# Start-up constants of the spatial branch: bias row loading and broadcast, split staging buffers, and placement of the row-sum work

A Trainium2 kernel in raw Bass for eight cores, reviewed for correctness before it was run.

## The reference

~~~python
import jax, jax.numpy as jnp
from jax import lax
import numpy as np
D_MODEL = 1024
BATCH = 8
SEQ = 8192
DEPTH = 2
CHUNK = 64
GMLP_BLOCK = 128
A_HEADS = 4
A_HEAD_DIM = 128
D_A = A_HEADS * A_HEAD_DIM
B_GROUPS = 4
D_B = 512
CONV_WIDTH = 3
D_FF = 2816
N_BRANCH = 2
D_IN = 2 * D_A + 3 * D_B + N_BRANCH * D_MODEL
RMS_EPS = 1e-6
LN_EPS = 1e-5
kernel_name = "hybrid_gmlp_shortconv_gated_encoder"
def rms_norm(x, g):
    xf = x.astype(jnp.float32)
    y = xf * lax.rsqrt(jnp.mean(xf * xf, axis=-1, keepdims=True) + RMS_EPS)
    return (y * g.astype(jnp.float32)).astype(x.dtype)
def layer_norm(x, g, b):
    xf = x.astype(jnp.float32)
    mu = jnp.mean(xf, axis=-1, keepdims=True)
    var = jnp.mean(jnp.square(xf - mu), axis=-1, keepdims=True)
    y = (xf - mu) * lax.rsqrt(var + LN_EPS)
    return (y * g.astype(jnp.float32) + b.astype(jnp.float32)).astype(x.dtype)
def causal_dwconv(x, w):
    k, c = w.shape
    return lax.conv_general_dilated(
        x, w[:, None, :].astype(x.dtype), window_strides=(1,), padding=[(k - 1, 0)],
        dimension_numbers=("NWC", "WIO", "NWC"), feature_group_count=c)
def spatial_mask():
    idx = jnp.arange(GMLP_BLOCK) // CHUNK
    return idx[None, :] <= idx[:, None]
def gmlp_branch(u, v, ln_g, ln_b, w_s, b_s, mask):
    bsz, s, _ = u.shape
    u = jax.nn.gelu(u)
    v = layer_norm(jax.nn.gelu(v), ln_g, ln_b)
    vb = v.reshape(bsz, s // GMLP_BLOCK, GMLP_BLOCK, A_HEADS, A_HEAD_DIM)
    w_m = jnp.where(mask[None], w_s, jnp.zeros((), w_s.dtype))
    f = jnp.einsum("hij,bnjhd->bnihd", w_m, vb) + b_s.T[None, None, :, :, None]
    return u * f.reshape(bsz, s, D_A)
def setup_inputs(seed: int = 0) -> dict:
    key = jax.random.key(seed)
    ks = jax.random.split(key, 20)
    n = jax.random.normal
    f32 = jnp.float32
    return {
        "x": n(ks[0], (BATCH, SEQ, D_MODEL), f32),
        "norm1_g": 1.0 + 0.02 * n(ks[1], (DEPTH, D_MODEL), f32),
        "w_in": n(ks[2], (DEPTH, D_MODEL, D_IN), f32) * D_MODEL ** -0.5,
        "b_gate": 0.02 * n(ks[3], (DEPTH, N_BRANCH * D_MODEL), f32),
        "gmlp_ln_g": 1.0 + 0.02 * n(ks[4], (DEPTH, D_A), f32),
        "gmlp_ln_b": 0.02 * n(ks[5], (DEPTH, D_A), f32),
        "w_spatial": n(ks[6], (DEPTH, A_HEADS, GMLP_BLOCK, GMLP_BLOCK), f32) * (0.5 * GMLP_BLOCK ** -0.5),
        "b_spatial": 1.0 + 0.02 * n(ks[7], (DEPTH, A_HEADS, GMLP_BLOCK), f32),
        "w_shortconv": n(ks[8], (DEPTH, CONV_WIDTH, D_B), f32) * CONV_WIDTH ** -0.5,
        "w_branch": n(ks[9], (DEPTH, N_BRANCH, D_A, D_MODEL), f32) * D_A ** -0.5,
        "w_out": n(ks[10], (DEPTH, D_MODEL, D_MODEL), f32) * D_MODEL ** -0.5,
        "norm2_g": 1.0 + 0.02 * n(ks[11], (DEPTH, D_MODEL), f32),
        "w_ffn_up": n(ks[12], (DEPTH, D_MODEL, 2 * D_FF), f32) * D_MODEL ** -0.5,
        "w_ffn_conv": n(ks[13], (DEPTH, CONV_WIDTH, D_FF), f32) * CONV_WIDTH ** -0.5,
        "b_ffn_conv": 0.02 * n(ks[14], (DEPTH, D_FF), f32),
        "w_ffn_down": n(ks[15], (DEPTH, D_FF, D_MODEL), f32) * D_FF ** -0.5,
        "final_g": 1.0 + 0.02 * n(ks[16], (D_MODEL,), f32),
    }
def reference(x, norm1_g, w_in, b_gate, gmlp_ln_g, gmlp_ln_b, w_spatial, b_spatial,
              w_shortconv, w_branch, w_out, norm2_g, w_ffn_up, w_ffn_conv, b_ffn_conv,
              w_ffn_down, final_g):
    mask = spatial_mask()
    cuts = [D_A, 2 * D_A, 2 * D_A + D_B, 2 * D_A + 2 * D_B, 2 * D_A + 3 * D_B,
            2 * D_A + 3 * D_B + D_MODEL]
    for l in range(DEPTH):
        h = rms_norm(x, norm1_g[l])
        z = h @ w_in[l]
        u, v, bg, cg, hb, ga, gb = jnp.split(z, cuts, axis=-1)
        y_a = gmlp_branch(u, v, gmlp_ln_g[l], gmlp_ln_b[l], w_spatial[l], b_spatial[l], mask)
        y_b = bg * causal_dwconv(cg * hb, w_shortconv[l])
        g_a = jax.nn.sigmoid(ga + b_gate[l, :D_MODEL])
        g_b = jax.nn.sigmoid(gb + b_gate[l, D_MODEL:])
        merged = g_a * (y_a @ w_branch[l, 0]) + g_b * (y_b @ w_branch[l, 1])
        x = x + merged @ w_out[l]
        h = rms_norm(x, norm2_g[l])
        up = h @ w_ffn_up[l]
        gate, val = up[..., :D_FF], up[..., D_FF:]
        gate = causal_dwconv(gate, w_ffn_conv[l]) + b_ffn_conv[l]
        x = x + (jax.nn.silu(gate) * val) @ w_ffn_down[l]
    return rms_norm(x, final_g)
~~~

## The kernel before

This version passed the check below.

Parts that the change does not touch are left out, as marked.

~~~python
import contextlib
import numpy as np
import concourse.bass as bass
import concourse.mybir as mybir
from concourse.bass_utils import run_bass_kernel_spmd
F32 = mybir.dt.float32
BF16 = mybir.dt.bfloat16
AF = mybir.ActivationFunctionType
ALU = mybir.AluOpType
D = 1024
DA = 512
DFF = 2816
DIN = 4608
DEPTH = 2
T = 512
NCH = 8
NFF = 22
NSCR = 5
NSQ = 2
NDN = 4
RMS_EPS = 1e-6
LN_EPS = 1e-5
LS = 140
O_N1G, O_BG, O_LNG, O_WSC, O_N2G, O_WFC, O_BFC, O_LNB = 0, 8, 24, 28, 40, 48, 114, 136
O_FG = 2 * LS
NS = O_FG + 8
A_NAMES = ["U", "V"] + ["C%d" % c for c in range(4)] + \
          ["M%d" % c for c in range(8)] + ["WO0", "WO1"]
A_SIZE = [{"U": 4096, "V": 4096, "C": 3072, "M": 3072, "W": 4096}[n[0]] for n in A_NAMES]
A_OFF = [sum(A_SIZE[:i]) for i in range(len(A_NAMES))]
A_TOT = sum(A_SIZE)
NUP = 11
UP_SZ = 4096
U_TOT = NUP * UP_SZ
DN_SZ = NFF * 128
D_TOT = NCH * DN_SZ
# ... lines 37 to 48 left out
class Prog:
    ENGS = ("pe", "act", "dve", "pool", "sp")
# ... lines 51 to 61 left out
    def aliases(self, b):
        if b.alias is None:
            b.alias = [a for a in self.placed if a is not b and a.lo < b.hi and b.lo < a.hi]
        return b.alias
    def add(self, eng, fn, rd=(), wr=(), dma=None):
        op = Op()
        op.eng = eng
# ... lines 69 to 118 left out
    def emit(self, block, sems):
# ... lines 120 to 125 left out
        def run(e, eng):
            waited = {}
            for op in self.q[e]:
# ... lines 129 to 139 left out
                if op.dma is not None:
                    ins.then_inc(sems[op.dma], 16)
                elif op.need:
                    ins.then_inc(sems[e], 1)
# ... lines 144 to 153 left out
        def _(v):
            run("dve", v)
        @block.gpsimd
        def _(g):
            run("pool", g)
        @block.sync
        def _(sp):
            run("sp", sp)
class Ring:
    def __init__(self, items):
        self.items = items
        self.i = 0
    def get(self):
        b, ap = self.items[self.i % len(self.items)]
        self.i += 1
        return b, ap
def build(S):
    NT = S // T
    nc = bass.Bass("TRN2", target_bir_lowering=False)
    P = Prog()
    x_d = nc.dram_tensor("x", [NT, 128, NCH * T], F32, kind="ExternalInput")
    o_d = nc.dram_tensor("out", [NT, 128, NCH * T], F32, kind="ExternalOutput")
    wa_d = nc.dram_tensor("w_mix", [DEPTH, 128, A_TOT], F32, kind="ExternalInput")
    wu_d = nc.dram_tensor("w_up", [DEPTH, 128, U_TOT], F32, kind="ExternalInput")
    wd_d = nc.dram_tensor("w_down", [DEPTH, 128, D_TOT], F32, kind="ExternalInput")
    sm_d = nc.dram_tensor("smalls", [128, NS], F32, kind="ExternalInput")
    wmt_d = nc.dram_tensor("wmt", [128, DEPTH * 4 * 128], F32, kind="ExternalInput")
    bsr_d = nc.dram_tensor("bsr", [1, DEPTH * DA], F32, kind="ExternalInput")
    dn_d = nc.dram_tensor("dnscratch", [DEPTH, NCH, 128, DN_SZ], BF16)
    xm_d = [nc.dram_tensor("xmid%d" % i, [NT, 128, NCH * T], F32) for i in range(3)]
    with contextlib.ExitStack() as es:
        arena = es.enter_context(nc.sbuf_tensor("arena", [128, 53208], F32))
        base = nc.sbuf_base - 53208 * 4
        cur = {"o": 0}
        def at(name, shape, dt, off):
            return nc.alloc_sbuf_tensor_at(name, [128] + list(shape), dt, offset=base + off)
        def take(name, shape, dt, nb, n=1):
            off = cur["o"]
            cur["o"] += -(-nb // 32) * 32
            return at(name, shape, dt, off), off
        Z = 106496 + 36896
        wA = at("wA", [A_TOT], BF16, 0)
        wU = at("wU", [U_TOT], BF16, 0)
        wD = at("wD", [NDN, DN_SZ], BF16, U_TOT * 2)
        o = A_TOT * 2
        vns = at("vns", [4, T], BF16, o)
        V_OFF = o
        yas = at("yas", [4, T], BF16, o)
        YA_OFF = o
        o += 4096
        ybs = at("ybs", [4, T], BF16, o)
        YB_OFF = o
        o += 4096
        gu = at("gu", [4, T], F32, o)
        mgs = at("mgs", [NCH, T], BF16, o)
        GU_OFF = o
        o += 8192
        gv = at("gv", [4, T], F32, o)
        GV_OFF = o
        o += 8192
        hs1 = at("hs1", [NCH, T], BF16, o)
        HS1_OFF = o
        o += 8192
        PB_ST = (T + 2) * 4
        pbs = at("pbs", [2, T + 2], F32, o)
        PB_OFF = o
        o += 2 * PB_ST
        assert o <= Z, (o, Z)
        o = (U_TOT + NDN * DN_SZ) * 2
        acts = at("acts", [NFF, T], BF16, o)
        AC_OFF = o
        o += NFF * T * 2
        gbs = at("gbs", [3, T + 2], F32, o)
        GB_OFF = o
        o += 3 * PB_ST
        Z = max(Z, o)
        cur["o"] = Z
        xs, X_OFF = take("xs", [2, NCH, T], F32, 2 * NCH * T * 4)
        hs0, HS0_OFF = take("hs0", [NCH, T], BF16, NCH * T * 2)
        scr, SC_OFF = take("scr", [NSCR, T], F32, NSCR * T * 4)
        sqs, SQ_OFF = take("sqs", [NSQ, T], BF16, NSQ * T * 2)
        sqf, SQF_OFF = take("sqf", [2, T], F32, 2 * T * 4)
        sqa, SQA_OFF = take("sqa", [T], F32, T * 4)
        rstd_sb, RS_OFF = take("rstd_sb", [T], F32, T * 4)
        sm, _ = take("sm", [NS], F32, NS * 4)
        wmt_b, _ = take("wmt_b", [DEPTH * 4, 128], BF16, DEPTH * 4 * 256)
        cst, _ = take("cst", [DEPTH * 4, 128], F32, DEPTH * 4 * 512)
        ones_b, _ = take("ones_b", [128], BF16, 256)
        halo_b, _ = take("halo_b", [4, 2], F32, 32)
        halo_g, _ = take("halo_g", [NFF, 2], F32, NFF * 8)
        stats, _ = take("stats", [4, 6], F32, 96)
        mv, _ = take("mv", [4, 2], F32, 32)
        sd4, _ = take("sd4", [4], F32, 16)
        rs4, _ = take("rs4", [4], F32, 16)
        nm4, _ = take("nm4", [4], F32, 16)
        assert cur["o"] <= 53208 * 4, cur["o"]
        wm_f = at("wm_f", [DEPTH * 4, 128], F32, X_OFF + 16384)
        bs_bc = at("bs_bc", [DEPTH * 4, 128], F32, X_OFF + 16384 + 4096)
        ones_f = at("ones_f", [128], F32, X_OFF + 16384 + 8192)
        psb = [es.enter_context(nc.psum_tensor("ps%d" % i, [128, T], F32)) for i in range(8)]
        NW = 8
        sem_names = ["pe", "act", "dve", "pool"] + ["d_m%d" % i for i in range(3)] + \
                    ["d_w%d" % i for i in range(NW)] + ["d_n%d" % i for i in range(NDN)] + \
                    ["d_x%d%d" % (b, h) for b in range(2) for h in range(NCH)] + \
                    ["d_s%d%d" % (b, q) for b in range(2) for q in range(4)]
        sems = {n: es.enter_context(nc.semaphore(n)) for n in sem_names}
        block = es.enter_context(nc.Block())
        cnt = {"w": 0}
        B_const = P.buf("const")
        B_cst = P.buf("cst")
        B_x = [[P.buf("x%d_%d" % (b, c), X_OFF + b * 16384 + c * 2048, X_OFF + b * 16384 + (c + 1) * 2048)
                for c in range(NCH)] for b in range(2)]
        B_stg = P.buf("stg", X_OFF + 16384, X_OFF + 16384 + 8704)
        B_hs = [[P.buf("h%d_%d" % (j, c), off + c * 1024, off + (c + 1) * 1024) for c in range(NCH)]
                for j, off in ((0, HS0_OFF), (1, HS1_OFF))]
        hs = [hs0, hs1]
        B_gu = [P.buf("gu%d" % c, GU_OFF + c * 2048, GU_OFF + (c + 1) * 2048) for c in range(4)]
        B_gv = [P.buf("gv%d" % c, GV_OFF + c * 2048, GV_OFF + (c + 1) * 2048) for c in range(4)]
        B_mg = [P.buf("mg%d" % c, GU_OFF + c * 1024, GU_OFF + (c + 1) * 1024) for c in range(NCH)]
        B_vn = [P.buf("vn%d" % c, V_OFF + c * 1024, V_OFF + (c + 1) * 1024) for c in range(4)]
        B_ya = [P.buf("ya%d" % c, YA_OFF + c * 1024, YA_OFF + (c + 1) * 1024) for c in range(4)]
        B_yb = [P.buf("yb%d" % c, YB_OFF + c * 1024, YB_OFF + (c + 1) * 1024) for c in range(4)]
        B_act = [P.buf("ac%d" % c, AC_OFF + c * 1024, AC_OFF + (c + 1) * 1024) for c in range(NFF)]
        B_wa = [P.buf("wa%d" % i, 2 * A_OFF[i], 2 * (A_OFF[i] + A_SIZE[i])) for i in range(len(A_NAMES))]
        B_wu = [P.buf("wu%d" % i, 2 * i * UP_SZ, 2 * (i + 1) * UP_SZ) for i in range(NUP)]
        B_wd = [P.buf("wd%d" % i, 2 * (U_TOT + i * DN_SZ), 2 * (U_TOT + (i + 1) * DN_SZ)) for i in range(NDN)]
        B_wt = [P.buf("wt%d" % i, 2 * i * DN_SZ, 2 * (i + 1) * DN_SZ) for i in range(NDN)]
        LB = X_OFF + ((4 * NT - 1) % 2) * 16384
        B_xh = [[P.buf("xh%d_%d" % (c, h), LB + c * 2048 + h * 1024, LB + c * 2048 + (h + 1) * 1024)
                 for h in range(2)] for c in range(NCH)]
        B_dnd = [[P.buf("dnd%d_%d" % (l, c)) for c in range(NCH)] for l in range(DEPTH)]
        B_xm = [[[P.buf("xm%d_%d_%d" % (i, n, q)) for q in range(4)] for n in range(NT)] for i in range(3)]
        B_halo_b = [P.buf("hb%d" % i) for i in range(4)]
        B_halo_g = [P.buf("hg%d" % i) for i in range(NFF)]
        B_st = P.buf("stats")
        B_rstd = P.buf("rstd", RS_OFF, RS_OFF + T * 4)
        B_rsh = [P.buf("rsh%d" % h, RS_OFF + h * T * 2, RS_OFF + (h + 1) * T * 2) for h in range(2)]
        B_ssh = [P.buf("ssh%d" % h) for h in range(2)]
        R_ps = Ring([(P.buf("ps%d" % i), psb[i]) for i in range(7)])
        B_ss = P.buf("ss")
        ps_ss = psb[7]
        R_scr = Ring([(P.buf("scr%d" % i), scr[:, i, :]) for i in range(NSCR)])
        R_sqf = Ring([(P.buf("sqf%d" % i), sqf[:, i, :]) for i in range(2)])
        B_sqa = P.buf("sqa")
        R_sq = Ring([(P.buf("sq%d" % i), sqs[:, i, :]) for i in range(NSQ)])
        def two(nm, t, off, n):
            return Ring([((P.buf("%s%d" % (nm, i), off + i * PB_ST + 8, off + (i + 1) * PB_ST),
                           P.buf("%sh%d" % (nm, i), off + i * PB_ST, off + i * PB_ST + 8)), t[:, i, :])
                         for i in range(n)])
        R_pb = two("pb", pbs, PB_OFF, 2)
        R_gb = two("gb", gbs, GB_OFF, 3)
        def smc(col):
            return sm[:, col:col + 1]
        def mm(out_ap, lhsT, rhs, start, stop, rd, wr):
            P.add("pe", lambda e: e.matmul(out_ap, lhsT=lhsT, rhs=rhs, start=start, stop=stop), rd=rd, wr=wr)
        def act_fn(out_ap, in_ap, func, rd, wr, scale=None, bias=None):
            kw = {}
            if scale is not None:
                kw["scale"] = scale
            if bias is not None:
                kw["bias"] = bias
            P.add("act", lambda e: e.activation(out=out_ap, in_=in_ap, func=func, **kw), rd=rd, wr=wr)
        def stt(out_ap, in0, scalar, in1, op0, op1, rd, wr):
            P.add("dve", lambda e: e.scalar_tensor_tensor(out=out_ap, in0=in0, scalar=scalar, in1=in1,
                                                          op0=op0, op1=op1), rd=rd, wr=wr)
        def tt(out_ap, in0, in1, op, rd, wr, eng="dve"):
            P.add(eng, lambda e: e.tensor_tensor(out=out_ap, in0=in0, in1=in1, op=op), rd=rd, wr=wr)
        def cp(out_ap, in_ap, rd, wr):
            P.add("dve", lambda e: e.tensor_copy(out=out_ap, in_=in_ap), rd=rd, wr=wr)
        def dma(eng, out_ap, in_ap, sem, rd, wr):
            P.add(eng, lambda e: e.dma_start(out=out_ap, in_=in_ap), rd=rd, wr=wr, dma=sem)
        PH = [("A", 0), ("F", 0), ("A", 1), ("F", 1)]
        NG = 4 * NT
        def wdma(out_ap, in_ap, wr, rd=()):
            dma("pool", out_ap, in_ap, "d_w%d" % (cnt["w"] % NW), rd, wr)
            cnt["w"] += 1
        def load_wA(l, i, rd=()):
            wdma(wA[:, A_OFF[i]:A_OFF[i] + A_SIZE[i]], wa_d.ap()[l, :, A_OFF[i]:A_OFF[i] + A_SIZE[i]], [B_wa[i]], rd)
        def load_wU(l, i):
            wdma(wU[:, i * UP_SZ:(i + 1) * UP_SZ], wu_d.ap()[l, :, i * UP_SZ:(i + 1) * UP_SZ], [B_wu[i]])
        def cast_wD(l, c, rd):
            wdma(dn_d.ap()[l, c, :, :], wd_d.ap()[l, :, c * DN_SZ:(c + 1) * DN_SZ], [B_dnd[l][c]], rd)
        def src_tile(ph, n):
            if ph == 0:
                return x_d, None
            return xm_d[ph - 1], B_xm[ph - 1][n]
        def load_x(g, parts=2, only=None, extra=()):
# ... lines 341 to 344 left out
            for h in range(parts):
# ... lines 346 to 348 left out
                rd = list(extra) + ([] if bufs is None else bufs[c0 // 2:(c0 + w + 1) // 2])
                dma("sp", xs[:, b, c0:c0 + w, :].rearrange("p c t -> p (c t)"),
                    d.ap()[n, :, c0 * T:(c0 + w) * T], "d_x%d%d" % (b, h), rd, B_x[b][c0:c0 + w])
        def store_x(g, q):
            ph, n = g // NT, g % NT
# ... lines 354 to 356 left out
            else:
                d, wr = xm_d[ph], [B_xm[ph][n][q]]
            dma("sp", d.ap()[n, :, 2 * q * T:2 * (q + 1) * T],
                xs[:, b, 2 * q:2 * q + 2, :].rearrange("p c t -> p (c t)"), "d_s%d%d" % (b, q),
                B_x[b][2 * q:2 * q + 2], wr)
        nst = {"n": 0, "pend": [], "add": None}
        def norm_sq(g, c, direct=False):
            b = g % 2
            if direct:
                qb, qap = R_sq.get()
                act_fn(qap, xs[:, b, c, :], AF.Square, rd=[B_x[b][c]], wr=[qb])
                nst["pend"].append((qb, qap))
                return
            if c == 0:
# ... lines 371 to 426 left out
        def stage_OUT(g):
            wbs = [aw("WO0"), aw("WO1")]
            for c in range(NCH):
# ... lines 430 to 432 left out
                for k in range(NCH):
                    mm(pap[:], wA[:, wo + k * 512 + cc * 128: wo + k * 512 + (cc + 1) * 128], mgs[:, k, :],
                       k == 0, k == NCH - 1, rd=[wb, B_mg[k]], wr=[pb_])
                residual(g, c, pb_, pap)
                if c % 2 == 1:
                    store_x(g, c // 2)
        def stage_V(g):
            j = hsel(g)
            wb, wo = aw("V")
            for b in range(4):
                pb_, pap = R_ps.get()
                for k in range(NCH):
                    mm(pap[:], hs[j][:, k, b * 128:(b + 1) * 128], wA[:, wo + k * 512: wo + (k + 1) * 512],
                       k == 0, k == NCH - 1, rd=[wb, B_hs[j][k]], wr=[pb_])
                act_fn(gv[:, b, :], pap[:], AF.Gelu_apprx_tanh, rd=[pb_], wr=[B_gv[b]])
                P.add("dve", lambda e, b=b: e.bn_stats(out=stats[:, b, :], in_=gv[:, b, :]),
                      rd=[B_gv[b]], wr=[B_st])
                P.add("dve", lambda e, b=b: e.bn_aggr(out=mv[:, b, :], in_=stats[:, b, :]),
                      rd=[B_st], wr=[B_st])
        def ln_finalize():
            act_fn(sd4[:], mv[:, :, 1], AF.Sqrt, rd=[B_st], wr=[B_st], bias=LN_EPS)
            P.add("dve", lambda e: e.reciprocal(out=rs4[:], in_=sd4[:]), rd=[B_st], wr=[B_st])
            stt(nm4[:], mv[:, :, 0], -1.0, rs4[:], ALU.mult, ALU.mult, rd=[B_st], wr=[B_st])
            for b in range(4):
                act_fn(vns[:, b, :], gv[:, b, :], AF.Identity, rd=[B_gv[b], B_st], wr=[B_vn[b]],
                       scale=rs4[:, b:b + 1], bias=nm4[:, b:b + 1])
        def spatial(l):
            so = l * LS
            ps = []
            for hd in range(4):
                pb_, pap = R_ps.get()
                for b in range(4):
                    mm(pap[:, b * 128:(b + 1) * 128], vns[:, b, hd * 128:(hd + 1) * 128],
                       wmt_b[:, l * 4 + hd, :], True, True, rd=[B_vn[b], B_cst], wr=[pb_])
                ps.append((pb_, pap))
            for hd, (pb_, pap) in enumerate(ps):
                p3 = pap[:].rearrange("p (b i) -> p b i", b=4)
                cb = cst[:, l * 4 + hd, :].unsqueeze(1).broadcast_to([128, 4, 128])
                stt(p3, p3, smc(so + O_LNG + hd), cb, ALU.mult, ALU.add, rd=[pb_, B_const, B_cst], wr=[pb_])
                tt(yas[:, hd, :], pap[:], gu[:, hd, :], ALU.mult, rd=[pb_, B_gu[hd]], wr=[B_ya[hd]])
        def conv_chunk(g, l, c):
            so = l * LS
            j = hsel(g)
            pbB, papB = R_ps.get()
            pbC, papC = R_ps.get()
            pbH, papH = R_ps.get()
            wb_, wo_ = aw("C%d" % c)
            for i, (pb_, pap_) in enumerate(((pbC, papC), (pbH, papH), (pbB, papB))):
                for k in range(NCH):
                    o_ = wo_ + i * 1024 + k * 128
                    mm(pap_[:], wA[:, o_:o_ + 128], hs[j][:, k, :],
                       k == 0, k == NCH - 1, rd=[wb_, B_hs[j][k]], wr=[pb_])
            csb, csap = R_scr.get()
            act_fn(csap, papC[:], AF.Copy, rd=[pbC], wr=[csb])
            (qb, qh), qap = R_pb.get()
            hb = B_halo_b[c]
            cp(qap[:, 0:2], halo_b[:, c, :], [hb], [qh])
            tt(qap[:, 2:T + 2], csap, papH[:], ALU.mult, rd=[csb, pbH], wr=[qb])
            act_fn(halo_b[:, c, :], qap[:, T:T + 2], AF.Copy, rd=[qb], wr=[hb])
            ab, aap = R_scr.get()
            act_fn(aap, qap[:, 2:T + 2], AF.Copy, rd=[qb, B_const], wr=[ab], scale=smc(so + O_WSC + 8 + c))
            stt(aap, qap[:, 1:T + 1], smc(so + O_WSC + 4 + c), aap, ALU.mult, ALU.add,
                rd=[qb, qh, ab, B_const], wr=[ab])
            stt(aap, qap[:, 0:T], smc(so + O_WSC + c), aap, ALU.mult, ALU.add,
                rd=[qb, qh, ab, B_const], wr=[ab])
            tt(ybs[:, c, :], aap, papB[:], ALU.mult, rd=[ab, pbB], wr=[B_yb[c]])
        def last_sums():
            norm_sum(1, True)
            norm_rstd()
        def gates_mm(g, l, c, between=None):
            so = l * LS
            j = hsel(g)
            w_, wo_ = aw("M%d" % c)
            res = []
            for (o_, bc) in ((wo_, 0), (wo_ + 1024, 8)):
                pb_, pap = R_ps.get()
                for k in range(NCH):
                    mm(pap[:], wA[:, o_ + k * 128: o_ + (k + 1) * 128], hs[j][:, k, :],
                       k == 0, k == NCH - 1, rd=[w_, B_hs[j][k]], wr=[pb_])
                if between is not None and bc == 0:
                    between()
                sb_, sap = R_scr.get()
                act_fn(sap, pap[:], AF.Sigmoid, rd=[pb_, B_const], wr=[sb_], bias=smc(so + O_BG + bc + c))
                res.append((sb_, sap))
            return res
        def branch_mm(c, sg):
            w_, wo_ = aw("M%d" % c)
            ps = []
            for (o_, ys, By) in ((wo_ + 2048, yas, B_ya), (wo_ + 2560, ybs, B_yb)):
                pb_, pap = R_ps.get()
                for k in range(4):
                    mm(pap[:], wA[:, o_ + k * 128: o_ + (k + 1) * 128], ys[:, k, :],
                       k == 0, k == 3, rd=[w_, By[k]], wr=[pb_])
                ps.append((pb_, pap))
            for (sb_, sap), (pb_, pap) in zip(sg, ps):
                tt(sap, sap, pap[:], ALU.mult, rd=[sb_, pb_], wr=[sb_])
            tt(mgs[:, c, :], sg[0][1], sg[1][1], ALU.add, rd=[sg[0][0], sg[1][0]], wr=[B_mg[c]])
        def tile_A(g):
            k, l = PH[g // NT]
            n = g % NT
            nxt = g + 1
            if g == 0:
                stage_U(g)
                init_consts()
                stage_V(g)
                load_x(nxt, extra=[B_gv[1]])
                ln_finalize()
            else:
                stage_V(g)
                ln_finalize()
                if n > 0:
                    stage_OUT(g - 1)
                load_x(nxt)
                stage_U(g)
                if n > 0:
                    spatial(l)
            for c in range(4):
                conv_chunk(g, l, c)
                if c == 0 and n == 0:
                    spatial(l)
            sq_at = {-1: (0, 1, 2), 0: (3, 4, 5), 1: (6, 7)}
            apply_at = {4: (0, 1), 5: (2, 3, 4), 6: (5, 6, 7)}
            sg = gates_mm(g, l, 0)
            for q in sq_at[-1]:
                norm_sq(nxt, q)
            for c in range(NCH):
                if c == 2:
                    norm_add(True)
                nsg = gates_mm(g, l, c + 1, last_sums if c == 3 else None) if c + 1 < NCH else None
                for a in apply_at.get(c, ()):
                    norm_apply(nxt, a)
                branch_mm(c, sg)
                for q in sq_at.get(c, ()):
                    norm_sq(nxt, q)
                sg = nsg
            if n == NT - 1:
                stage_OUT(g)
        def tile_F(g):
            k, l = PH[g // NT]
            so = l * LS
            n = g % NT
            nxt = g + 1 if g + 1 < NG else None
            last = g // NT == 3
            tail = nxt is None
            j = hsel(g)
            st8 = {}
            def s1(c):
                i, jj = c // 2, c % 2
                wb_, wo_ = B_wu[i], i * UP_SZ
                pg, apg = R_ps.get()
                pv, apv = R_ps.get()
                for (pb_, ap_, off) in ((pg, apg, 0), (pv, apv, 256)):
                    for kk in range(NCH):
                        mm(ap_[:], wU[:, wo_ + kk * 512 + off + jj * 128: wo_ + kk * 512 + off + (jj + 1) * 128],
                           hs[j][:, kk, :], kk == 0, kk == NCH - 1, rd=[wb_, B_hs[j][kk]], wr=[pb_])
                (gb_, gh_), gap = R_gb.get()
# ... lines 589 to 592 left out
                ab, aap = R_scr.get()
                act_fn(aap, apg[:], AF.Identity, rd=[pg, B_const], wr=[ab],
                       scale=smc(so + O_WFC + 2 * NFF + c), bias=smc(so + O_BFC + c))
                st8[c] = (gb_, gh_, gap, ab, aap, pv, apv)
            def s2(c):
                gb_, gh_, gap, ab, aap, pv, apv = st8[c]
                stt(aap, gap[:, 1:T + 1], smc(so + O_WFC + NFF + c), aap, ALU.mult, ALU.add,
                    rd=[gb_, gh_, ab, B_const], wr=[ab])
                stt(aap, gap[:, 0:T], smc(so + O_WFC + c), aap, ALU.mult, ALU.add,
                    rd=[gb_, gh_, ab, B_const], wr=[ab])
                act_fn(aap, aap, AF.Silu, rd=[ab], wr=[ab])
            def s3(c):
                gb_, gh_, gap, ab, aap, pv, apv = st8[c]
                tt(acts[:, c, :], aap, apv[:], ALU.mult, rd=[ab, pv], wr=[B_act[c]])
                del st8[c]
            for it in range(NFF + 2):
                if it < NFF:
                    s1(it)
                    fin = last and n > 0
                    if fin:
                        if it == 0:
                            norm_add(True)
                            norm_sum(1, True)
                        if it == 1:
                            rstd_sqrt()
# ... lines 618 to 623 left out
                    if nxt is not None:
# ... lines 625 to 631 left out
                        if it == 20:
                            norm_add(True)
                if tail and 12 <= it <= 15:
                    load_tail(it - 12)
# ... lines 636 to 639 left out
            HEAD = 3
            KS = 17
# ... lines 642 to 661 left out
            for c in range(HEAD):
                pb_, pap = R_ps.get()
                pend.append((c, pb_, pap, slots[c] % NDN))
                dn_group(c, 0, KS, pb_, pap, slots[c] % NDN)
                if c == 1 and nxt is not None:
                    norm_sum(1, True)
                    norm_rstd()
            for (c, pb_, pap, s_) in pend:
                dn_group(c, KS, NFF, pb_, pap, s_)
                dn_end(c, pb_, pap, s_)
            for c in range(HEAD, NCH):
                pb_, pap = R_ps.get()
                dn_group(c, 0, NFF, pb_, pap, slots[c] % NDN)
                dn_end(c, pb_, pap, slots[c] % NDN)
        def load_tail(i):
            dma("sp", wU[:, i * DN_SZ:(i + 1) * DN_SZ], dn_d.ap()[DEPTH - 1, NDN + i, :, :], "d_n%d" % i,
                [B_dnd[DEPTH - 1][NDN + i]], [B_wt[i]])
        def tail_F(g):
            n, b = g % NT, g % 2
            W = T // 2
            slots = [dn["acq"] + c for c in range(NDN)]
            act_fn(nm4[:, 0:1], sm[:, 0:1], AF.Sqrt, rd=[B_const, B_act[NFF - 1]], wr=[B_st], scale=0.0, bias=1.0)
            def half(h, pre, bg):
                t0, t1 = h * W, (h + 1) * W
                tok = slice(t0, t1)
                prev = None
                def sums(c, qb, qap):
                    mm(ps_ss[:, tok], ones_b[:], qap, c == 0, c == NCH - 1, rd=[qb, B_const], wr=[B_ssh[h]])
                for c in range(NCH):
                    if c < NDN:
                        wb_, wt_, wo_ = B_wd[slots[c] % NDN], wD, (slots[c] % NDN)
                        wap = lambda kk, s_=wo_: wD[:, s_, kk * 128:(kk + 1) * 128]
                    else:
                        wb_ = B_wt[c - NDN]
                        wap = lambda kk, o_=(c - NDN) * DN_SZ: wU[:, o_ + kk * 128: o_ + (kk + 1) * 128]
                    pb_, pap = R_ps.get()
                    for kk in range(NFF):
                        mm(pap[:, 0:W], wap(kk), acts[:, kk, tok], kk == 0, kk == NFF - 1,
                           rd=[wb_, B_act[kk]], wr=[pb_])
                        if kk == 10 and pre is not None:
# ... lines 702 to 706 left out
                    xb = B_xh[c][h]
                    tt(xs[:, b, c, tok], xs[:, b, c, tok], pap[:, 0:W], ALU.add, rd=[xb, pb_], wr=[xb])
                    qb, qap = R_sq.get()
                    act_fn(qap[:, 0:W], xs[:, b, c, tok], AF.Square, rd=[xb], wr=[qb])
                    prev = (c, qb, qap[:, 0:W])
                    for _ in range(2):
                        if bg:
                            bg.pop(0)()
                return lambda: sums(*prev)
            def finish(h):
                tok = slice(h * W, (h + 1) * W)
                rb = B_rsh[h]
                act_fn(rstd_sb[:, tok], ps_ss[:, tok], AF.Sqrt, rd=[B_ssh[h]], wr=[rb], scale=1.0 / D, bias=RMS_EPS)
                def recip():
                    P.add("dve", lambda e: e.reciprocal(out=rstd_sb[:, tok], in_=rstd_sb[:, tok]), rd=[rb], wr=[rb])
                def apply(c):
                    xb = B_xh[c][h]
                    stt(xs[:, b, c, tok], xs[:, b, c, tok], smc(O_FG + c), rstd_sb[:, tok], ALU.mult, ALU.mult,
                        rd=[xb, rb, B_const], wr=[xb])
                    if c % 2 == 1:
                        q = c // 2
                        dma("sp", o_d.ap()[n, :, 2 * q * T:2 * (q + 1) * T].rearrange("p (c t) -> p c t", c=2)[:, :, tok],
                            xs[:, b, 2 * q:2 * q + 2, tok], "d_s%d%d" % (b if h == 0 else 1 - b, q),
                            [B_xh[c - 1][h], xb], [])
                return [recip] + [lambda c=c: apply(c) for c in range(NCH)]
            bg = []
            def close0(end):
                end()
                bg.extend(finish(0))
            end0 = half(0, None, [])
            end1 = half(1, lambda: close0(end0), bg)
            assert not bg
            end1()
            for fn in finish(1):
                fn()
        def final_apply(g, c):
            b = g % 2
            stt(xs[:, b, c, :], xs[:, b, c, :], smc(O_FG + c), rstd_sb[:], ALU.mult, ALU.mult,
                rd=[B_x[b][c], B_rstd, B_const], wr=[B_x[b][c]])
        dn = {"acq": 0, "ld": 0}
        NDQ = DEPTH * NT * NCH
        def load_dn():
            q = dn["ld"]
            if q >= NDQ:
                return
            dn["ld"] += 1
            l, c, s_ = q // (NT * NCH), q % NCH, q % NDN
            if q % (NT * NCH) < NDN and q > 0 and not dn.get("ok"):
                dn["ld"] -= 1
                return
            dma("sp", wD[:, s_, :], dn_d.ap()[l, c, :, :], "d_n%d" % s_, [B_dnd[l][c]], [B_wd[s_]])
        def first_dn(l):
            dn["ok"] = True
            assert dn["ld"] == l * NT * NCH
            for _ in range(NDN):
                load_dn()
            dn["ok"] = False
        rows = []
        def row_sums():
            P.add("dve", lambda e: e.memset(wm_f[64:128, :, 0:64], 0.0), rd=[B_stg], wr=[B_stg])
            for l in range(DEPTH):
                pb_, pap = R_ps.get()
                mm(pap[:], ones_f[:], wm_f[:, l * 4:(l + 1) * 4, :], True, True, rd=[B_stg], wr=[pb_])
                rows.append((pb_, pap))
        def init_consts():
            P.add("dve", lambda e: e.tensor_copy(out=wmt_b[:], in_=wm_f[:]), rd=[B_stg], wr=[B_cst])
            for l, (pb_, pap) in enumerate(rows):
                for hd in range(4):
                    a = l * 4 + hd
                    stt(cst[:, a, :], pap[:, hd * 128:(hd + 1) * 128], smc(l * LS + O_LNB + hd), bs_bc[:, a, :],
                        ALU.mult, ALU.add, rd=[pb_, B_stg, B_const], wr=[B_cst])
        dma("sp", sm[:], sm_d.ap()[:, :], "d_m0", (), [B_const])
        load_x(0, parts=8)
        for i in range(len(A_NAMES)):
            load_wA(0, i, [B_x[0][2]] if i == 0 else ())
        P.add("dve", lambda e: e.memset(ones_b[:], 1.0), wr=[B_const])
        P.add("dve", lambda e: e.memset(ones_f[:], 1.0), wr=[B_stg])
        P.add("dve", lambda e: e.memset(halo_b[:], 0.0), wr=B_halo_b)
        P.add("dve", lambda e: e.memset(halo_g[:], 0.0), wr=B_halo_g)
        dma("sp", wm_f[:].rearrange("p a i -> p (a i)"), wmt_d.ap()[:, :], "d_m1", (), [B_stg])
        dma("sp", bs_bc[:].rearrange("p a i -> p (a i)"), bsr_d.ap()[0:1, :].broadcast_to([128, DEPTH * DA]),
            "d_m2", (), [B_stg])
        for c in range(NCH):
            norm_sq(0, c, True)
            norm_sum(1, c == NCH - 1)
        row_sums()
        norm_rstd()
        for c in range(NCH):
            norm_apply(0, c)
        for g in range(NG):
            ph, n = g // NT, g % NT
            kind, l = PH[ph]
            if n == 0 and ph >= 2:
                if kind == "A":
                    P.add("dve", lambda e: e.memset(halo_b[:], 0.0), wr=B_halo_b)
                else:
                    P.add("dve", lambda e: e.memset(halo_g[:], 0.0), wr=B_halo_g)
            if kind == "A":
                tile_A(g)
            else:
                tile_F(g)
            if ph < 2 and 3 <= n < 3 + NCH:
                cast_wD(ph, n - 3, [B_hs[hsel(g + 1)][NCH - 1]])
            if n == NT - 1 and ph < 3:
                if kind == "A":
                    for i in range(NUP):
                        load_wU(l, i)
                    first_dn(l)
                else:
                    for i in range(len(A_NAMES)):
                        load_wA(l + 1, i)
        for b in range(2):
            for q in range(4):
                P.final.append(("sp", "d_s%d%d" % (b, q)))
        P.emit(block, sems)
    return nc
def _cols(v):
    return np.ascontiguousarray(v.reshape(-1, 128).T)
def _taps(w):
    k, m = w.shape
    n = m // 128
    return np.ascontiguousarray(w.reshape(k, n, 128).transpose(2, 0, 1).reshape(128, k * n))
def _smalls(inp):
    parts = []
    for l in range(DEPTH):
        parts += [_cols(inp["norm1_g"][l]), _cols(inp["b_gate"][l]), _cols(inp["gmlp_ln_g"][l]),
                  _taps(inp["w_shortconv"][l]), _cols(inp["norm2_g"][l]), _taps(inp["w_ffn_conv"][l]),
                  _cols(inp["b_ffn_conv"][l]), _cols(inp["gmlp_ln_b"][l])]
# ... lines 835 to 841 left out
def _mix(inp, l):
    win, wbr, wo = inp["w_in"][l], inp["w_branch"][l], inp["w_out"][l]
    parts = []
    for n in A_NAMES:
        c = int(n[-1]) if len(n) > 1 else 0
        if n[0] == "U":
            cols = [win[:, 0:DA]]
        elif n[0] == "V":
            cols = [win[:, DA:2 * DA]]
        elif n[0] == "C":
            cols = [win[:, o + c * 128: o + (c + 1) * 128] for o in (3 * DA, 4 * DA, 2 * DA)]
        elif n[0] == "M":
            cols = [win[:, o + c * 128: o + (c + 1) * 128] for o in (5 * DA, 5 * DA + D)]
            cols += [wbr[i][:, c * 128:(c + 1) * 128] for i in range(2)]
        else:
# ... lines 857 to 867 left out
_NC_CACHE = {}
def kernel(**inputs):
# ... lines 870 to 873 left out
    NT = S // T
# ... lines 875 to 877 left out
    shared = {
        "w_mix": np.ascontiguousarray(np.stack([_mix(inp, l) for l in range(DEPTH)])),
        "w_up": np.ascontiguousarray(np.stack([_up(inp["w_ffn_up"][l]) for l in range(DEPTH)])),
        "w_down": np.ascontiguousarray(np.stack([_down(inp["w_ffn_down"][l]) for l in range(DEPTH)])),
        "smalls": _smalls(inp),
        "wmt": np.ascontiguousarray(inp["w_spatial"].transpose(3, 0, 1, 2).reshape(128, DEPTH * 4 * 128)),
        "bsr": np.ascontiguousarray(inp["b_spatial"].reshape(1, DEPTH * DA)),
    }
    in_maps = []
# ... lines 887 to 897 left out
~~~

## The change

The kernel builds `cst`, the spatial row sum times the layer-norm bias plus `b_spatial`, once at start-up. Instead of a DMA that replicates the bias row over 128 partitions, the change loads one row into partition 0. A one-row matmul against `ones_f[0:1, :]` then broadcasts it through PSUM, and the result is added on the vector engine. The staging area is tracked as three separate buffers, and the row sums and constants move behind `stage_V` of the first tile, so that the first projections do not wait for this work.

~~~diff
--- before.py
+++ after.py
@@ -247,9 +247,9 @@
         rs4, _ = take("rs4", [4], F32, 16)
         nm4, _ = take("nm4", [4], F32, 16)
         assert cur["o"] <= 53208 * 4, cur["o"]
         wm_f = at("wm_f", [DEPTH * 4, 128], F32, X_OFF + 16384)
-        bs_bc = at("bs_bc", [DEPTH * 4, 128], F32, X_OFF + 16384 + 4096)
+        bsr = at("bsr", [DEPTH * DA], F32, X_OFF + 16384 + 4096)
         ones_f = at("ones_f", [128], F32, X_OFF + 16384 + 8192)
         psb = [es.enter_context(nc.psum_tensor("ps%d" % i, [128, T], F32)) for i in range(8)]
         NW = 8
         sem_names = ["pe", "act", "dve", "pool"] + ["d_m%d" % i for i in range(3)] + \
@@ -262,9 +262,11 @@
         B_const = P.buf("const")
         B_cst = P.buf("cst")
         B_x = [[P.buf("x%d_%d" % (b, c), X_OFF + b * 16384 + c * 2048, X_OFF + b * 16384 + (c + 1) * 2048)
                 for c in range(NCH)] for b in range(2)]
-        B_stg = P.buf("stg", X_OFF + 16384, X_OFF + 16384 + 8704)
+        B_wm = P.buf("wmf", X_OFF + 16384, X_OFF + 16384 + 4096)
+        B_bs = P.buf("bsr", X_OFF + 16384 + 4096, X_OFF + 16384 + 8192)
+        B_of = P.buf("onesf", X_OFF + 16384 + 8192, X_OFF + 16384 + 8704)
         B_hs = [[P.buf("h%d_%d" % (j, c), off + c * 1024, off + (c + 1) * 1024) for c in range(NCH)]
                 for j, off in ((0, HS0_OFF), (1, HS1_OFF))]
         hs = [hs0, hs1]
         B_gu = [P.buf("gu%d" % c, GU_OFF + c * 2048, GU_OFF + (c + 1) * 2048) for c in range(4)]
@@ -532,10 +534,11 @@
             n = g % NT
             nxt = g + 1
             if g == 0:
                 stage_U(g)
+                stage_V(g)
+                row_sums()
                 init_consts()
-                stage_V(g)
                 load_x(nxt, extra=[B_gv[1]])
                 ln_finalize()
             else:
                 stage_V(g)
@@ -762,35 +765,38 @@
                 load_dn()
             dn["ok"] = False
         rows = []
         def row_sums():
-            P.add("dve", lambda e: e.memset(wm_f[64:128, :, 0:64], 0.0), rd=[B_stg], wr=[B_stg])
+            P.add("dve", lambda e: e.memset(wm_f[64:128, :, 0:64], 0.0), rd=[B_wm], wr=[B_wm])
             for l in range(DEPTH):
                 pb_, pap = R_ps.get()
-                mm(pap[:], ones_f[:], wm_f[:, l * 4:(l + 1) * 4, :], True, True, rd=[B_stg], wr=[pb_])
+                mm(pap[:], ones_f[:], wm_f[:, l * 4:(l + 1) * 4, :], True, True, rd=[B_of, B_wm], wr=[pb_])
                 rows.append((pb_, pap))
         def init_consts():
-            P.add("dve", lambda e: e.tensor_copy(out=wmt_b[:], in_=wm_f[:]), rd=[B_stg], wr=[B_cst])
+            P.add("dve", lambda e: e.tensor_copy(out=wmt_b[:], in_=wm_f[:]), rd=[B_wm], wr=[B_cst])
             for l, (pb_, pap) in enumerate(rows):
                 for hd in range(4):
                     a = l * 4 + hd
-                    stt(cst[:, a, :], pap[:, hd * 128:(hd + 1) * 128], smc(l * LS + O_LNB + hd), bs_bc[:, a, :],
-                        ALU.mult, ALU.add, rd=[pb_, B_stg, B_const], wr=[B_cst])
+                    P.add("dve", lambda e, a=a, hd=hd, l=l, pap=pap: e.tensor_scalar(
+                        out=cst[:, a, :], in0=pap[:, hd * 128:(hd + 1) * 128], scalar1=smc(l * LS + O_LNB + hd),
+                        scalar2=None, op0=ALU.mult), rd=[pb_, B_const], wr=[B_cst])
+                qb_, qap = R_ps.get()
+                mm(qap[:], ones_f[0:1, :], bsr[0:1, l * DA:(l + 1) * DA], True, True, rd=[B_of, B_bs], wr=[qb_])
+                c4 = cst[:, l * 4:(l + 1) * 4, :].rearrange("p a i -> p (a i)")
+                tt(c4, c4, qap[:], ALU.add, rd=[B_cst, qb_], wr=[B_cst])
         dma("sp", sm[:], sm_d.ap()[:, :], "d_m0", (), [B_const])
         load_x(0, parts=8)
         for i in range(len(A_NAMES)):
             load_wA(0, i, [B_x[0][2]] if i == 0 else ())
         P.add("dve", lambda e: e.memset(ones_b[:], 1.0), wr=[B_const])
-        P.add("dve", lambda e: e.memset(ones_f[:], 1.0), wr=[B_stg])
+        P.add("dve", lambda e: e.memset(ones_f[:], 1.0), wr=[B_of])
         P.add("dve", lambda e: e.memset(halo_b[:], 0.0), wr=B_halo_b)
         P.add("dve", lambda e: e.memset(halo_g[:], 0.0), wr=B_halo_g)
-        dma("sp", wm_f[:].rearrange("p a i -> p (a i)"), wmt_d.ap()[:, :], "d_m1", (), [B_stg])
-        dma("sp", bs_bc[:].rearrange("p a i -> p (a i)"), bsr_d.ap()[0:1, :].broadcast_to([128, DEPTH * DA]),
-            "d_m2", (), [B_stg])
+        dma("sp", wm_f[:].rearrange("p a i -> p (a i)"), wmt_d.ap()[:, :], "d_m1", (), [B_wm])
+        dma("sp", bsr[0:1, :], bsr_d.ap()[:, :], "d_m2", (), [B_bs])
         for c in range(NCH):
             norm_sq(0, c, True)
             norm_sum(1, c == NCH - 1)
-        row_sums()
         norm_rstd()
         for c in range(NCH):
             norm_apply(0, c)
         for g in range(NG):
~~~

## The check

The check is the build for the chip, then a run in the instruction-level simulator with its race detector on. The run must end, and the outputs must be finite and agree with the reference within bounds. The ways it can end:

A. it passes
B. a data race: two accesses to the same memory (SBUF, PSUM or DRAM) that nothing orders, a PSUM bank conflict among them
C. a semaphore race: a wait that different increments can meet, or an increment or clear that is not ordered with a wait and can change what the wait sees
D. deadlock or hang: instructions wait on each other for ever, whether the build finds the cycle, the simulator stops, or the run times out
E. NaN or inf turns up in an output or on the way
F. wrong values: finite, but they differ from the reference by more than the check allows
G. a read of memory that was never written or still holds another tile's data, or an access out of bounds
H. the build refuses the kernel: no space, an operand or instruction that the hardware rules do not allow, or a check of the builder such as low-precision accumulation
I. the chip stops the program with an error

## The review, before the run

**Staging memory reused by x.** `wm_f`, `bsr` and `ones_f` lie in slot 1 of `xs`, at +0, +4096 and +8192 bytes. `B_wm` covers 0..4096, which is chunks 0 and 1. `B_bs` covers 4096..8192, chunks 2 and 3. `B_of` covers 8192..8704, part of chunk 4. The three ranges are disjoint and match the tensors: 8·128·4 = 4096, 1024·4 = 4096 and 128·4 = 512.

All three are placed buffers created before the first `P.add`, so the cached list in `aliases` includes them. `load_x(nxt, extra=[B_gv[1]])` still follows `init_consts()` in program order. It therefore sees the last staging readers: the row-sum matmuls, the `wmt_b` copy and the two bias matmuls. Safe.

**Writers and readers of staging.**
- `wm_f`: the `d_m1` DMA, then the DVE memset (`rd=[B_wm], wr=[B_wm]`), then the matmuls and the copy. Ordered.
- `bsr`: the `d_m2` DMA writes `[B_bs]` and the matmul lists `rd=[B_of, B_bs]`. Ordered.
- `ones_f`: a DVE memset on `B_of`, named by both kinds of matmul. Ordered.

The two DMAs no longer wait for the `ones_f` memset, and their bytes do not overlap it. `d_m1` and `d_m2` each count one transfer, to 16.

**Uninitialised reads.** Only partition 0 of `bsr` is written. The matmul reads `bsr[0:1, ...]` and `ones_f[0:1, :]`, so K = 1 and no NaN partition enters.

**PSUM ring.** `row_sums` takes two ring entries and `init_consts` takes two more. Four consecutive entries of a ring of seven cannot collide, and each reader is added before its bank comes round. The ring's starting position shifts for later stages, but their holding distances do not depend on rotation. Each output is 512 fp32, one bank, with start and stop both true. `ps_ss` is not involved.

**Deadlock.** Dependencies point back in program order, and each engine queue follows that order. PE runs U, V, two row sums, then bias 0 and bias 1. DVE runs the V statistics, memset, copy, four scalings, an add, four scalings, an add. The first scaling waits on a row sum that needs the memsets and a free bank, and each add waits on a bias matmul. No cycle.

**Same-engine hazard on `cst`.** Four `tensor_scalar` writes precede `tt(c4, c4, qap[:], ...)`, which names `B_cst` as read and written. This is the same dependency pattern as the `aap` chains in `conv_chunk`, which passed. `spatial` follows later and reads `B_cst`.

**Operands.** The add has one PSUM and one SBUF tensor input. This respects the limit of one PSUM tensor input per VectorE instruction, which the Trainium skill's PSUM page gives. `tensor_scalar` reads one PSUM tensor and a [128,1] fp32 scalar. The lambda binds `a`, `hd`, `l` and `pap`, so no late binding. `scalar2=None` with only `op0` is an ordinary one-operation form, though no other use is visible.

**Layout and numerics.** The bias matmul gives `out[p, n] = bsr[l*512 + n]`, and n = hd·128 + i matches `cst[:, l*4+hd, i]`. `wm_f` is [j, (l h), i], and clearing j ≥ 64, i < 64 is the reference mask. It still precedes both the copy and the row sums. The fp32 product with 1.0 and the separate add change nothing beyond rounding.

**Least trusted place.** `at("bsr", ...)` gives the SBUF tensor the name already used by `nc.dram_tensor("bsr", ...)`. The old name was `bs_bc`, and all other visible tensor names are distinct across memories. If the builder keeps one namespace without renaming, the build stops there. If lookup by name picks the wrong tensor, the input row could be left unfilled. Nothing visible states a uniqueness rule. Dependency buffers have a separate list, so `P.buf("bsr", ...)` adds no risk by itself. This suspicion stays open; the dataflow suspicions close.

Chances: A 0.60, B 0.04, C 0.01, D 0.02, E 0.02, F 0.02, G 0.03, H 0.25, I 0.01.

Forecast: A.

## The result

The version passed the check. It also gave the right result on a Trainium2 chip.

## Why

The version passed the check and gave the right result on a chip. No earlier try and no run with a part left out is shown. What follows is read from the code, and every failure named for a slip is not run.

**Staging shared with `xs` slot 1.** `B_wm`, `B_bs` and `B_of` cover offsets 0..4096, 4096..8192 and 8192..8704 of that slot. These are the extents of `wm_f` (8·128·4 bytes), `bsr` (1024·4) and `ones_f` (128·4). Each access names the part it touches: `rd=[B_of, B_wm]` for the row sums and `rd=[B_of, B_bs]` for the bias matmuls.

`load_x(nxt, extra=[B_gv[1]])` stays after `row_sums()` and `init_consts()`. The load that overwrites the slot is therefore added after every staging reader, and overlapping ranges are matched by `a.lo < b.hi and b.lo < a.hi`. Had the load been added first, the tracker would not have made it wait for the row sums and bias matmuls, and x could have overwritten the weights and bias before they were read.

**Order of the two moved calls.** `row_sums()` fills `rows` and clears `wm_f[64:128, :, 0:64]`. `init_consts()` then loops over `rows` and copies `wm_f` to `wmt_b`. With the calls swapped, `rows` would be empty, `cst` would never be written, and the copy would hold the unmasked weights.

**One written partition.** The DMA fills only `bsr[0:1, :]`. The matmul takes `ones_f[0:1, :]` and `bsr[0:1, l * DA:(l + 1) * DA]`, a contraction over one partition, so each output row is the bias row times 1.0. Full-height operands would have contracted over 127 partitions of `bsr` that nothing shown writes before then; the simulator fills such memory with NaN.

**Operands on the vector engine.** The row sum and the broadcast bias are both in PSUM. The code scales the row sum into `cst` in SBUF and then runs `tt(c4, c4, qap[:], ALU.add, ...)`, which has one PSUM input. The old form was one `scalar_tensor_tensor` with `bs_bc` in SBUF. Keeping it and putting `qap` in place of `bs_bc` would have given one instruction two PSUM tensor inputs. The Trainium skill's PSUM page says that the second is then read as zeros without an error, so on a chip `b_spatial` would have dropped out.

**Chain on `cst`.** Each scaling has `wr=[B_cst]`, and the add has `rd=[B_cst, qb_], wr=[B_cst]`. `spatial` reads `B_cst` later, on both the tensor and the vector engine. The in-place `aap` chain in `conv_chunk` declares its dependencies in the same way and was in the version that passed.

**PSUM ring and progress.** The row sums take two entries and the bias matmuls two more, out of seven. The readers of both row sums are added before the ring returns to those entries. Apart from earlier work in their engines' queues, the row sums wait only on the staging DMA, the memsets and free banks, and the bias matmuls only on `ones_f`, the `bsr` DMA and free banks. The vector engine's wait for them closes no cycle.

**Layout.** Column n = hd·128 + i of the bias output matches `cst[:, l*4+hd, i]`, through `rearrange("p a i -> p (a i)")`.

**Not settled.** An SBUF tensor and a DRAM tensor now both bear the name `bsr`. The pass shows that this did no harm here. It does not show whether the builder renames one of them, keeps separate names for each memory, or resolves by handle. Nor does any run shown say whether the move made the kernel faster.

## On a chip

The VectorE page reports that a same-engine read after write with no semaphore between can return stale data on trn2, which bears on the `cst` chain. Whether the tracker puts a wait between two instructions of one engine stands in lines that are left out. The result reports a right outcome on a Trainium2 chip, which is evidence for this version; how many runs stand behind it, nothing shown says.

## The review in hindsight

The forecast was right. The deciding step was to follow each staging range to its last reader and find `load_x(nxt, extra=[B_gv[1]])` still behind them: "It therefore sees the last staging readers". The checks of the one-partition contraction, of the single PSUM input of the add and of the dependency chain on `cst` closed the other serious routes, the last by likeness to a chain that had passed, since the lines that place the waits are left out.

The largest doubt was the shared name `bsr`, and a refused build was put at 0.25. The review itself says "Nothing visible states a uniqueness rule". No visible line could close the doubt, since no earlier pair of visible tensors shared a name, so leaving it open was fair. The weight rested on a rule that was only supposed.

One small limit: "PE runs U, V, two row sums" is given as the order, though the body of `stage_U` is left out. The argument against a cycle does not need more of it than that it is added first.

## What to carry to other kernels

When a staging area inside a reused buffer is split into finer tracked ranges, compare each range with its tensor's bytes, and check that every staging reader is added before the load that takes the space back. When a replicating DMA becomes a one-row matmul, see that both operands are cut to the partition that is written. See also that the VectorE instruction that uses the result still has only one PSUM tensor input, since the Trainium skill's PSUM page says that a second one reads as zeros without an error.
